# A change to a kernel

A Trainium2 kernel in raw Bass. Each change is traced through the code before it is run; then its result is given, and at the end why.

## The inputs

From the reference program:

~~~python
D_MODEL = 1024
BATCH = 1
SEQ = 512
DEPTH = 1
HEAD_DIM = 64
SWA_HEADS = 8
SWA_KV_HEADS = 2
SWA_WINDOW = 128
DSA_HEADS = 8
DSA_KV_RANK = 128
IDX_HEADS = 8
IDX_DIM = 64
IDX_TOPK_MAX = 256
DSA_QBLOCK = 128
REL_BUCKETS = 32
REL_MAX_DIST = 128
N_SELF_HEADS = SWA_HEADS + DSA_HEADS
MEM_LEN = 256
MEM_HEADS = 4
MEM_HEAD_DIM = D_MODEL // MEM_HEADS
D_FF = 4 * D_MODEL
DN_ALPHA = (2.0 * DEPTH) ** 0.25
DN_BETA = (8.0 * DEPTH) ** -0.25
LN_EPS = 1e-5
NEG_INF = -1e30
IN_SPLITS = (SWA_HEADS * HEAD_DIM,
             SWA_KV_HEADS * HEAD_DIM,
             SWA_KV_HEADS * HEAD_DIM,
             DSA_HEADS * HEAD_DIM,
             DSA_KV_RANK,
             IDX_HEADS * IDX_DIM,
             IDX_DIM,
             IDX_HEADS)
D_IN = sum(IN_SPLITS)
MIX_WIDTH = (SWA_HEADS + DSA_HEADS) * HEAD_DIM
DEPTH_2 = 2
NUM_MIXERS = 4
RMS_EPS = 1e-6
ROPE_THETA = 500000.0
ATTN_BLOCK = 128
SSM_D_INNER = 2 * D_MODEL
SSM_HEAD_DIM = 64
SSM_D_STATE = 128
SSM_N_GROUPS = 8
def setup_inputs(seed=0):
    out = dict(first_inputs(seed))
    for name, value in second_inputs(seed + 1).items():
        if name != "x":
            out[name + "_2"] = value
    return out
def setup_inputs(seed=0):
    import zlib
    import numpy as np
    out = dict(_drawn_inputs(seed))
    spreads = {}
    factors = {'ln_emb_b': 3.269,
     'b_in': 5.532,
     'swa_sinks': 8.0,
     'dsa_kv_norm_g': 7.299,
     'idx_k_ln_g': 5.038,
     'idx_k_ln_b': 8.0,
     'b_o': 4.535,
     'ln1_b': 3.667,
     'xa_bq': 8.0,
     'xa_bkv': 7.695,
     'xa_bo': 4.431,
     'ln2_b': 3.874,
     'b_up': 7.208,
     'b_down': 5.194,
     'ln3_b': 3.869,
     'final_norm_w_2': 2.852,
     'ssm_conv_b_2': 2.93,
     'ssm_D_2': 6.553,
     'ssm_norm_w_2': 3.889,
     'mla_q_norm_w_2': 8.0,
     'mla_kv_norm_w_2': 8.0}
    for name, (base, spread) in spreads.items():
        noise = np.random.default_rng([zlib.crc32(name.encode()), seed]).standard_normal(out[name].shape)
        drawn = base * np.exp(spread * noise) if base else spread * noise
        out[name] = __import__('jax').numpy.asarray(drawn.astype(out[name].dtype))
    for name, factor in factors.items():
        out[name] = (out[name] * factor).astype(out[name].dtype)
    return out
~~~

## The kernel

This version passes the check below. Parts that the changes do not touch are left out, as marked.

~~~python
import concourse.bass as bass
from concourse import mybir
from contextlib import ExitStack
from collections import deque
import numpy as np
F32 = mybir.dt.float32
F32R = mybir.dt.float32r
ACT = mybir.ActivationFunctionType
ALU = mybir.AluOpType
AX = mybir.AxisListType.X
T, D = 512, 1024
ALPHA = 2.0 ** 0.25
# ... lines 13 to 37 left out
        full(key, 8, 256, lambda I, c=cols: _slab(I["w_in"][0], c))
    values((5, 6, 7))
    for key, cols in [("qa", ar(qa, qa + 256)), ("qa", ar(qa + 256, qa + 512)), ("kv", ar(512, 768))]:
        full(key, 8, 256, lambda I, c=cols: _slab(I["w_in"][0], c))
# ... lines 42 to 135 left out
def constants():
    i = np.arange(128)
    f = np.float32
    ident = np.eye(128, dtype=f)
# ... lines 140 to 142 left out
    flip = ident[::-1].copy()
# ... lines 144 to 148 left out
    cst = np.concatenate([ident, tri, stri, causal, flip, cos4, sin4], axis=1)
# ... lines 150 to 161 left out
        self.engine = engine
        self.passed = {}
    def wait_ge(self, sem, n):
        if self.passed.get(sem.name, 0) < n:
            self.passed[sem.name] = n
            self.engine.wait_ge(sem, n)
# ... lines 168 to 192 left out
def program(nc, x, memT, wall, cols, rows, cst, hot, table, wuk, wuv, fin, out, scr):
    ctx = ExitStack()
    with ctx:
        sems = {}
        def S(name):
            if name not in sems:
                sems[name] = ctx.enter_context(nc.semaphore(name))
            return sems[name]
        order = Order({"ps": 8, "tmp": 4, "LG": 3, "QL": 2, "mx": 3, "mb": 3, "XDT": 2, "XDE": 2, "BTK": 2,
                       "CBM": 2, "STT": 3, "GY": 1, "PM": 2, "PMT": 2, "mm": 4})
        def on(sem, *step, i=None):
            return S(sem), order.value(sem, step, i)
# ... lines 205 to 208 left out
        def sb(name, shape, dt=F32, at=None):
            n = 4
            for s in shape[1:]:
                n *= s
            off = top[0] if at is None else at
            if at is None:
                top[0] += (n + 31) // 32 * 32
            assert off + n <= 229344, (name, off + n)
            return nc.alloc_sbuf_tensor_at(name, shape, dt, offset=off)
# ... lines 218 to 228 left out
        rw_at = top[0]
        RW = sb("RW", [128, NROW])
        kt_at = top[0]
        KT = sb("KT", [128, 5 * 128])
        ident, tri, stri, causal, flip = (KT[:, 128 * i:128 * i + 128] for i in range(5))
# ... lines 234 to 238 left out
        stat_at = top[0]
        rstd = sb("rstd", [128, T])
        LNS = sb("LNS", [128, 4, 24])
        top[0] = stat_at + 4096
# ... lines 243 to 260 left out
        SC = [SCB[:, 0:256], SCB[:, 256:640], SCB[:, 640:1152]]
        IW = sb("IW", [128, 4, 8])
        st_at = top[0]
        mxs = [sb(f"mx{i}", [128, 16]) for i in range(3)]
        mbs = [sb("mb0", [128, 32]), sb("mb1", [128, 32]), sb("mb2", [128, 32], at=kt_at + 2048)]
        st = sb("st", [128, 64], at=st_at)
        m8 = sb("m8", [128, 8], at=st_at + 256)
        QLS = [sb("QL0", [128, 4, 128]), sb("QL1", [128, 4, 128], at=b_at + 28672)]
        IQ = sb("IQ", [128, 4, T], at=b_at)
        QB = sb("QB", [128, 4, T], at=b_at + 8192)
        CBT = sb("CBT", [128, T], at=b_at + 24576)
        IKW = sb("IKW", [128, T], at=b_at + 26624)
        IKT = sb("IKT", [128, T], at=b_at + 24576)
        CK = sb("CK", [128, 4, 128], at=b_at + 26624)
        VAT = sb("VAT", [128, T], at=b_at + 28672)
        CT = sb("CT", [128, T], at=b_at + 30720)
        LG = [sb(f"LG{i}", [128, 4, T], at=x_at + 8192 * i) for i in range(3)]
        PT = sb("PT", [128, 4, T], at=x_at + 24576)
        OLAT = sb("OLAT", [128, 8, T], at=pb + 8192)
        WUK = sb("WUK", [128, 4, 128], at=stat_at)
        WUV = sb("WUV", [128, 8, 64], at=stat_at + 2048)
        top[0] = pb
        QX = sb("QX", [128, 8, T])
        PX = sb("PX", [128, 2, 4, 256])
        PXT = sb("PXT", [128, 4, T])
        mxx = sb("mxx", [128, 32])
        top[0] = kv_at
        B2H = sb("B2H", [128, 8, T], F32R)
        B2L = sb("B2L", [128, 8, T], F32R)
        top[0] = kv_at
        DT = sb("DT", [128, 4, 32])
        AA = sb("AA", [128, 4, 32])
        DTE = sb("DTE", [128, 4, 32])
        DEC = sb("DEC", [128, 4, 32])
        negA = sb("negA", [32, 1])
        XS = [sb(f"XS{i}", [128, 2, T]) for i in range(2)]
        BT = [sb(f"BT{i}", [128, T]) for i in range(2)]
        CTs = [sb(f"CTs{i}", [128, T]) for i in range(2)]
        ZS = [sb(f"ZS{i}", [128, 2, T]) for i in range(2)]
        XDT = [sb(f"XDT{i}", [128, 256]) for i in range(2)]
# ... lines 301 to 309 stand in the diff
        ECG = sb("ECG", [128, 4, T - 128])
        STT = [sb(f"STT{i}", [128, 256]) for i in range(3)]
        GY = sb("GY", [128, 2, T])
        top[0] = kv_at
        CS = sb("CS", [128, 2, T])
        QCH = sb("QCH", [128, 5, T], F32R)
        QCL = sb("QCL", [128, 5, T], F32R)
        KR = sb("KR", [128, T], at=stat_at + 2048)
        QC = sb("QC", [128, 5, T], at=top[0])
        QN = [sb(f"QN{i}", [128, 2, T]) for i in range(2)]
        QR = [sb(f"QR{i}", [128, T]) for i in range(2)]
        KN = [sb(f"KN{i}", [128, 2, T], at=b_at + 8192 + 4096 * i) for i in range(2)]
        VV = [sb(f"VV{i}", [128, 4, 256], at=b_at + 24576 + 4096 * i) for i in range(2)]
        ZM = [sb(f"ZM{i}", [128, 2, T]) for i in range(2)]
        PM = [sb(f"PM{i}", [128, T]) for i in range(2)]
        PMT = [sb(f"PMT{i}", [128, 4, 128]) for i in range(2)]
        G = sb("G", [128, D], at=x_at)
        Y = sb("Y", [128, 4, D], at=x_at + 4096)
        mms = [sb(f"mm{i}", [128, 4]) for i in range(4)]
        pools = {"ps": banks, "tmp": tmps, "LG": LG, "QL": QLS, "mx": mxs, "mb": mbs, "XDT": XDT, "XDE": XDE,
                 "BTK": BTK, "CBM": CBM, "STT": STT, "GY": [GY], "PM": PM, "PMT": PMT, "mm": mms}
        def slot(*key):
            i, _, pool = order.place[key]
            return pools[pool][i]
        def taken(e, *key):
            for sem, n in order.place[key][1]:
                e.wait_ge(S(sem), n)
            return slot(*key)
        def f32(ap):
            return ap.bitcast(F32)
        colat = {}
        o = 0
        for name, n, _ in column_list():
            colat[name] = o
            o += n
        def col(name, k=0):
            return C[:, colat[name] + k:colat[name] + k + 1]
        rowat = {}
        o = 0
        for name, n, _ in row_list():
# ... lines 350 to 365 left out
        HALF = (slice(0, 256), slice(256, T))
# ... lines 367 to 473 left out
        def one(signal_n, key, pool, sem, at=0):
# ... lines 475 to 584 left out
        SPEC = {
# ... lines 586 to 599 left out
            "al": lambda e, j: ({"a_al": 8}, []),
            "wuk": lambda: ({}, []),
            "pj": pj_slots,
            "bt0": lambda: ({"p_bt": 1, "d_bt": 21, "a_bt": 12},
                            [("open", ("bc",), "ps"), ("open", ("bi",), "ps"), ("open", ("bt",), "tmp"), ("open", ("ikn",), "tmp"),
                             ("close", ("bi",), [("d_bt", 7)]), ("close", ("bt",), [("a_bt", 10)]), ("close", ("bc",), [("d_bt", 0)])]),
            "bt1": lambda: ({"p_bt": 2, "a_kt": 2},
                            [("open", ("bi1",), "ps"), ("close", ("bi1",), [("a_kt", 1)]), ("close", ("ikn",), [("p_bt", 1)]),
                             ("open", ("bc1",), "ps"), ("close", ("bc1",), [("a_kt", 2)])]),
            "ix": lambda n, h: ({"p_ix": 1, "a_ix": 1, "d_ix": 2 if h == 7 else 1},
                                [("open", ("ix", n, h), "ps"), ("open", ("ixt", n, h), "tmp"),
                                 ("close", ("ix", n, h), [("a_ix", 0)]), ("close", ("ixt", n, h), [("d_ix", 1)])]),
            "tk": lambda n, q: ({"d_tk": 4 + (q == 7)}, []),
            "va": lambda: one({"p_va": 1, "a_va": 1}, ("va",), "ps", "a_va"),
            "sl": swa_logits,
            "dq": lambda n, g: ({"p_dq": 2, "a_dq": 2},
                                [("open", ("QL", n, g), "QL")]
                                + [x for b in range(2) for x in (("open", ("dq", n, g, b), "ps"),
                                                                 ("close", ("dq", n, g, b), [("a_dq", b + 1)]))]),
            "dl": dsa_logits,
            "ex": lambda w, n, g, i: ({"a_ex": 2 if w == "d" else 4 if g else 5}, []),
            "tu": turns,
            "rd": lambda w, n, g: ({"d_rd": 2 if w == "s" else 1}, []),
            "rc": inverses,
            "db": masked_bias,
            "sv": lambda n: ({"p_sv": 1}, [("open", ("sv", n), "ps")]),
            "ss": lambda n: ({"d_ss": 1, "a_ss": 1, "g_ss": 1},
                             [("close", ("sv", n), [("d_ss", 0)]), ("close", ("ri", "s", n, 0), [("a_ss", 0), ("g_ss", 0)])]),
            "do": lambda n, g: ({"p_do": 1}, [("open", ("do", n, g), "ps")]),
            "ds": lambda n, g: ({"d_ds": 1}, [("close", ("do", n, g), [("d_ds", 0)]),
                                              ("close", ("ri", "d", n, g), [("d_ds", 0)])]),
            "mv": lambda u_, j, part: ({"p_mv": 1, "a_vm": 1} if part else {},
                                       [("close", ("mv", u_, j), [("a_vm", 0)])] if part else [("open", ("mv", u_, j), "ps")]),
            "uv": lambda i: ({"p_uv": 1, "a_uv": 1, "d_uv": 1},
                             [("open", ("uv", i), "ps"), ("close", ("uv", i), [("d_uv", 0)])]),
            "cs": lambda h: ({"p_cs": 2, "d_cs": 3}, [("open", ("cs", h, i), "ps") for i in range(2)]),
            "ce": lambda h: ({"a_ce": 4, "d_ce": 5}, [("close", ("cs", h, i), [("a_ce", 2 * i + 2)]) for i in range(2)]),
            "ct": lambda h: ({"p_ct": 2, "d_ct": 1, "a_ct": 1},
                             [("open", ("ct", h, 0), "ps"), ("close", ("ct", h, 0), [("d_ct", 0)]),
                              ("open", ("ct", h, 1), "ps"), ("close", ("ct", h, 1), [("a_ct", 0)])]),
            "cv": lambda h: ({"p_cv": 2, "a_cvv": 2, "d_cvv": 2},
# ... lines 641 to 647 stand in the diff
            "gate": lambda g: ({"a_gate": 6}, []),
            "g0": scan0,
            "g1": scan1,
            "g2": lambda g: ({"d_gy": 4, "a_gs": 2},
                             [("open", ("GY", g), "GY"), ("close", ("y", g, 0), [("d_gy", 1)]), ("open", ("gs", g, 0), "tmp"),
                              ("close", ("y", g, 1), [("d_gy", 3)]), ("open", ("gs", g, 1), "tmp")]),
            "g3": lambda g: ({"p_gv": 2, "a_gr": 2},
                             [("open", ("gv", g), "ps"), ("close", ("gs", g, 0), [("p_gv", 1)]),
                              ("close", ("gs", g, 1), [("p_gv", 2)]), ("open", ("gr", g), "tmp"),
                              ("close", ("gv", g), [("a_gr", 1)])]),
            "g4": lambda g: ({"d_gn": 2, "a_yh": 2, "d_yl": 2},
                             [("close", ("gr", g), [("d_gn", 0)]), ("close", ("GY", g), [("d_yl", 0)])]),
            "cst": lambda: ({}, []),
            "lq": lambda k: ({"a_ls": 1}, [("open", ("ls", k), "tmp")]),
            "lt": latent,
            "kn": lambda p: ({"p_kn": 2, "a_kn": 2},
                             [x for m in range(2) for x in (("open", ("kn", p, m), "ps"),
                                                            ("close", ("kn", p, m), [("a_kn", m + 1)]))]),
            "vv": lambda p, j: one({"p_vv": 1, "a_vv": 1}, ("vv", p, j), "ps", "a_vv"),
            "zs": lambda p: ({"a_zs": 1}, []),
            "qk": mla_logits,
            "pt": mla_turn,
            "pv": mla_values,
            "fg": lambda: ({}, []),
            "ft": lambda tb, c: ({}, [("open", ("fo", tb, c), "ps")]),
            "fo": lambda tb, c: ({"p_fo": 1, "a_fs": 1}, []) if c else ({"p_fo": 1, "a_fs": 1, "d_fb": 2},
                                                                      [("close", ("fo", tb, 0), [("d_fb", 0)])]),
            "fr": lambda tb: ({"a_fr": 2, "a_fn": 1, "d_fn": 1}, [("close", ("fo", tb, 1), [("d_fn", 0)])]),
        }
        def emit(kind, *a):
            order.add((kind, *a), *SPEC[kind](*a))
        at = [0]
        held = []
        def unit_done(lo="g_lo", hold=False):
            at[0] += 1
            u = at[0] + NSPL - 1
            if u < len(units):
                low[u] = lo
                held.append(u)
                if not hold:
                    release()
# ... lines 689 to 1054 left out
        for g in range(1, 8):
            main = group_in(g)
            if g == 1:
# ... lines 1058 to 1061 left out
                emit("dc1")
# ... lines 1063 to 1153 left out
        ALL = slice(0, T)
# ... lines 1155 to 1213 left out
        def tensor_program(e):
            def mm(o_, l, r_, start, stop):
                return nc.tensor.matmul(o_, l, r_, start=start, stop=stop, skip_group_check=True)
            def tr(o_, i_):
                k = i_.shape[0]
                return nc.tensor.transpose(o_, i_, ident[0:k, 0:k])
            def turn(o_, i_, start):
                return nc.tensor.matmul(o_, i_, ident, start=start, stop=False, is_transpose=True, skip_group_check=True)
# ... lines 1222 to 1262 left out
            def pj(u, m, j, part):
# ... lines 1264 to 1268 left out
                c = slice(128 * m, 128 * m + 128)
# ... lines 1270 to 1300 left out
            def to(ep, tb, c):
                u = token_unit(ep, c)
                ts_ = slice(128 * tb, 128 * tb + 128)
# ... lines 1304 to 1333 left out
            def fo(tb, c):
                u = place["mo"][-1]
                ts_ = slice(128 * tb, 128 * tb + 128)
                cs_ = slice(512 * c, 512 * c + 512)
# ... lines 1338 to 1370 left out
            def bt0():
# ... lines 1372 to 1374 left out
                for j in range(4):
                    c = slice(128 * j, 128 * j + 128)
# ... lines 1377 to 1390 left out
            def ix(n, h):
                N = 128 * (n + 1)
                pr = slice(64 * (h % 2), 64 * (h % 2) + 64)
# ... lines 1394 to 1396 left out
                mm(o_[:, 0:N], IQ[pr, h // 2, 128 * n:128 * n + 128], IKT[pr, 0:N], True, True).then_inc(S("p_ix"), 1)
# ... lines 1398 to 1403 left out
            def sl(n, g):
                w = 256 if n else 128
                ks = 128 * (n - 1) if n else 0
                for b in range(2):
                    o_ = taken(e, "sl", n, g, b)
                    e.wait_ge(*on("a_win", *last_part(first["kv"], 1, None)))
                    pr = slice(64 * b, 64 * b + 64)
                    for a in range(2):
                        h = 4 * g + b + 2 * a
                        t = mm(o_[:, a * w:a * w + w], QA[pr, h // 2, 128 * n:128 * n + 128], KA[pr, g, ks:ks + w], True, True)
                    t.then_inc(S("p_lg"), 1)
            def dq(n, g):
                for b in range(2):
# ... lines 1417 to 1419 left out
                    pr = slice(64 * b, 64 * b + 64)
                    for a in range(2):
                        h = 4 * g + b + 2 * a
                        t = mm(o_[:, 128 * a:128 * a + 128], WUK[pr, h // 2, :], QB[pr, h // 2, 128 * n:128 * n + 128], True, True)
# ... lines 1424 to 1443 left out
            def rc(w, n, g):
# ... lines 1445 to 1447 left out
                if w == "s":
                    for i in range(2):
                        at_ = 128 * (2 * g + i)
                        for b in range(2):
                            t = mm(o_[64 * b:64 * b + 64, at_:at_ + 128], small[:, 16 + 4 * g + 2 * i + b:17 + 4 * g + 2 * i + b].to_broadcast([128, 64]),
                                   ident, True, True)
                else:
                    for a in range(4):
                        t = tr(o_[:, 128 * a:128 * a + 128], small[:, 8 + a:9 + a].to_broadcast([128, 128]))
# ... lines 1457 to 1479 left out
            def mv(u_, j, part):
                u = place["wv"][u_]
                h, l = weights(u, 8)
                c = slice(128 * j, 128 * j + 128)
# ... lines 1484 to 1507 left out
                    o_ = taken(e, "cs", h, i)
                    e.wait_ge(*on("a_qx", *last_part(u, 1, 1 if info[u][3] == "in" else None)))
                    for a in range(2):
                        n = 2 * i + a
                        for d in range(2):
                            t = mm(o_[:, 256 * a:256 * a + 256], QX[:, 2 * h + d, 128 * n:128 * n + 128], KM[:, 2 * h + d, :],
                                   d == 0, d == 1)
                    t.then_inc(S("p_cs"), 1)
            def ct(h):
                e.wait_ge(*on("d_ce", "ce", h))
                for j in range(2):
                    o_ = taken(e, "ct", h, j)
                    for n in range(4):
                        t = tr(o_[:, 128 * n:128 * n + 128], PX[:, h % 2, n, 128 * j:128 * j + 128])
                    t.then_inc(S("p_ct"), 1)
            def cv(h):
                for d in range(2):
                    k = 2 * h + d
                    o_ = taken(e, "cv", h, d)
                    e.wait_ge(*on("a_vm", "mv", 3, 1, 1))
                    for j in range(2):
                        e.wait_ge(*on("a_ct" if j else "d_ct", "ct", h))
                        t = mm(o_[:, :], VM[:, j, 128 * k:128 * k + 128], PXT[:, 2 * (h % 2) + j, :], j == 0, j == 1)
                    t.then_inc(S("p_cv"), 1)
            def dc0():
                o_ = taken(e, "dc", 0)
                e.wait_ge(*on("d_dt", *last_part(first["dt"], 0, None)))
                for c in range(4):
                    cc = slice(128 * c, 128 * c + 128)
                    tr(o_[:, 64 * c:64 * c + 32], DTT[:, 1, cc])
                    t = tr(o_[:, 64 * c + 32:64 * c + 64], DTT[:, 0, cc])
                t.then_inc(S("p_dc"), 1)
            def dc1():
                o_ = taken(e, "dc", 1)
                e.wait_ge(*on("d_dc", "dc0"))
                mm(o_[:, 0:128], stri, AA[:, :, :], True, True)
                mm(o_[:, 128:256], on1[:, :], AA[:, :, :], True, True)
                mm(o_[:, 256:384], tri, AA[:, :, :], True, True).then_inc(S("p_dc"), 1)
                o_ = taken(e, "dc", 2)
                for c in range(4):
                    t = mm(o_[0:32, 128 * c:128 * c + 128], AA[:, c, :], tri, True, True)
# ... lines 1549 to 1560 stand in the diff
                o_ = taken(e, "ga", g, c)
                e.wait_ge(*on("a_gate", "gate", g, i=2))
                tr(o_[:, 0:128], xs[:, 0, cc])
                tr(o_[:, 128:256], xs[:, 1, cc])
                e.wait_ge(*on("a_gate", "gate", g, i=3))
                tr(o_[:, 256:384], bt[:, cc]).then_inc(S("p_ga"), 1)
                o_ = taken(e, "cb", g, c)
                e.wait_ge(*on("a_gate", "gate", g, i=4))
                mm(o_[:, 0:128], bt[:, cc], ct_[:, cc], True, True).then_inc(S("p_cb"), 1)
            def g1(g, c):
                cc = slice(128 * c, 128 * c + 128)
                ys = [taken(e, "y", g, a) if c == 0 else slot("y", g, a) for a in range(2)]
                xdt = slot("XDT", g, c)
                e.wait_ge(*on("d_xd", "g0", g, c))
                e.wait_ge(*on("d_es", "g0", g, c))
                if c:
                    e.wait_ge(*on("d_st", "g1", g, c - 1))
                    e.wait_ge(*on("g_ec", "g0", g, c))
                    state = slot("STT", g, c - 1)
                for h in range(4):
                    o_ = ys[h // 2][64 * (h % 2):64 * (h % 2) + 64, cc]
                    t = mm(o_, xdt[:, 64 * h:64 * h + 64], ESG[:, h, cc], True, c == 0)
                    if c:
                        t = mm(o_, state[:, 64 * h:64 * h + 64], ECG[:, h, 128 * c - 128:128 * c], False, True)
                t.then_inc(S("p_y"), 1)
                if c < 3:
                    o_ = taken(e, "st", g, c)
                    e.wait_ge(*on("a_bk", "g0", g, c))
                    e.wait_ge(*on("g_xe", "g0", g, c))
                    mm(o_[:, 0:256], slot("BTK", g, c)[:, :], slot("XDE", g, c)[:, :], True, True).then_inc(S("p_st"), 1)
            def g3(g):
                o_ = taken(e, "gv", g)
                for a in range(2):
                    e.wait_ge(*on("a_gs", "g2", g, i=a + 1))
                    mm(o_[:, :], on256[:, :], slot("gs", g, a)[:, :], a == 0, a == 1).then_inc(S("p_gv"), 1)
            def lt(k0):
                k1 = {0: 3, 3: 5}[k0]
                o_ = taken(e, "lv", k0)
                for k in range(k0, k1):
                    e.wait_ge(*on("a_ls", "lq", k))
                    mm(o_[:, :], on1[:, :], slot("ls", k)[:, :], k == k0, k == k1 - 1).then_inc(S("p_lt"), 1)
            def kn(p):
# ... lines 1603 to 1605 left out
                for m in range(2):
                    o_ = taken(e, "kn", p, m)
                    c = slice(128 * m, 128 * m + 128)
# ... lines 1609 to 1612 left out
            def vv(p, j):
                h, l = weights(unit_of("ukv", p), 2)
                bank = taken(e, "vv", p, j)
                for a in range(2):
                    c = slice(128 * (j + a), 128 * (j + a) + 128)
# ... lines 1618 to 1623 left out
            def qk(p, n):
                i = p % 2
                N = 128 * (n + 1)
                c = slice(128 * n, 128 * n + 128)
# ... lines 1628 to 1635 left out
                for a in range(2):
                    pr = slice(64 * a, 64 * a + 64)
                    mm(outs[a][:, 0:N], QR[i][pr, c], KR[pr, 0:N], False, True).then_inc(S("p_qk"), 1)
# ... lines 1639 to 1647 left out
            def pv(p, n):
                i = p % 2
                c = slice(128 * n, 128 * n + 128)
# ... lines 1651 to 1658 left out
            play(dict(pj=pj, to=to, tp=tp, rb0=rb0, rb1=rb1, sq=sq, bt0=bt0, bt1=bt1, ix=ix, va=va, sl=sl, dq=dq, dl=dl, tu=tu, rc=rc,
                      sv=sv, do=do, mv=mv, uv=uv, cs=cs, ct=ct, cv=cv, dc0=dc0, dc1=dc1, sx=sx, g0=g0, g1=g1, g3=g3, lt=lt,
# ... lines 1661 to 1663 left out
        def scalar_program(e):
            def act(o_, i_, func, bias=0.0, scale=1.0, accum=None):
                if accum is None:
                    return nc.scalar.activation(o_, i_, func, bias=bias, scale=scale)
                return nc.scalar.activation(o_, i_, func, bias=bias, scale=scale, accum_out=accum)
# ... lines 1669 to 1679 left out
            def mem(i):
                ks = slice(4 * i, 4 * i + 4)
                e.wait_ge(S(f"s_m{i}"), 16)
                act(MH[:, ks, :], MEM[:, ks, :], ACT.Copy).then_inc(S("a_mh"), 1)
            def split(u):
# ... lines 1685 to 1690 left out
                for i in range(hi_pieces(u)):
                    if u == 0:
                        e.wait_ge(S("s_raw0" if i > 1 else "s_first"), 16)
                    c = slice(n * i, n * i + n)
                    act(whi[u % NSPL][:, c], raw[u % NRAW][:, c], ACT.Copy).then_inc(S("a_hi"), 1)
            def rb1(i):
                e.wait_ge(*on("p_fl", "rb1", i))
                act(BIAS[:, 2 * i:2 * i + 2, :], slot("fl", i)[:, :].rearrange("p (a b) -> p a b", a=2), ACT.Copy
# ... lines 1699 to 1719 left out
            def fr(tb):
# ... lines 1721 to 1728 left out
                act(Y[:, tb, 0:512], Y[:, tb, 0:512], ACT.Copy, scale=rs_).then_inc(S("a_fn"), 1)
# ... lines 1730 to 1741 left out
            def nm(ep, j, q):
# ... lines 1743 to 1745 left out
                if ep in (0, 1, 2):
                    if ep in PREV:
                        e.wait_ge(*x_last(PREV[ep]))
                    for f in range(2):
                        k = 2 * q + f
                        e.wait_ge(*on("d_n", "nm", ep, j, q, i=f + 1))
                        act(XH[:, k, hs], R[:, k, hs], ACT.Copy).then_inc(S("a_xh"), 1)
                    return
                for k in range(3 * q, min(3 * q + 3, 8)):
                    e.wait_ge(*x_last(PREV[ep]))
                    e.wait_ge(*on("d_n", "nm", ep, j, q, i=k - 3 * q + 1))
                    act(XH[:, k, hs], slot("nt", ep, j, k)[:, 0:256], ACT.Copy).then_inc(S("a_xh"), 1)
# ... lines 1758 to 1764 left out
            def pj(u, m, j, part):
# ... lines 1766 to 1782 left out
                elif key == "kv":
                    for g in range(2):
                        pr, other = slice(64 * g, 64 * g + 64), slice(64 - 64 * g, 128 - 64 * g)
                        act(KA[pr, g, :], ps[pr, :], ACT.Identity, col("b_in", 10)[pr, :]).then_inc(S("a_win"), 1)
                        e.wait_ge(*on("a_win", "pj", u, m, j, part, i=2 * g + 1))
                        act(KA[other, g, :], KA[pr, g, :], ACT.Copy).then_inc(S("a_win"), 1)
# ... lines 1789 to 1807 left out
                elif key == "z":
                    group_free(meta)
                    act(ZS[meta % 2][:, m, :], ps, ACT.Copy).then_inc(S("a_z"), 1)
# ... lines 1811 to 1820 left out
                elif key == "cq":
                    k = 2 * (u - first["cq"]) + m
                    latent_free()
                    act(QC[:, k, :], ps, ACT.Copy).then_inc(S("a_qc"), 1)
                elif key == "uq":
                    pair_free(meta)
                    act(QN[meta % 2][:, m, :], ps, ACT.Copy).then_inc(S("a_qn"), 1)
                elif key == "mz":
# ... lines 1829 to 1832 left out
                    act(ZM[meta % 2][:, m, :], ps, ACT.Copy).then_inc(S("a_mz"), 1)
# ... lines 1834 to 1846 left out
            def bt0():
# ... lines 1848 to 1856 left out
                for j in range(4):
                    c = slice(128 * j, 128 * j + 128)
# ... lines 1859 to 1863 left out
            def bt1():
                e.wait_ge(*on("p_bt", "bt1", i=1))
                e.wait_ge(*on("d_bt", "bt0"))
                act(IKT[:, :], slot("bi1")[:, :], ACT.Copy).then_inc(S("a_kt"), 1)
                e.wait_ge(*on("p_bt", "bt1"))
                act(CT[:, :], slot("bc1")[:, :], ACT.Copy).then_inc(S("a_kt"), 1)
# ... lines 1870 to 1874 left out
            def va():
                e.wait_ge(*on("p_va", "va"))
                act(VA[:, :, :], slot("va")[:, :].rearrange("p (j c) -> p j c", j=4), ACT.Copy).then_inc(S("a_va"), 1)
# ... lines 1878 to 1891 left out
            def tu(w, n, g):
                for j in range(key_blocks(w, n)):
# ... lines 1894 to 1897 left out
                    act(PT[:, (2 * g if w == "s" else 0) + j, :], slot("tu", w, n, g, j)[:, :], ACT.Copy).then_inc(S("a_tu"), 1)
            def rc(w, n, g):
# ... lines 1900 to 1904 left out
                act(buf[:, :], slot("rc", *key)[:, :], ACT.Copy).then_inc(S("a_rc"), 1)
            def ss(n):
                e.wait_ge(*on("d_ss", "ss", n))
                act(BH[:, 0:4, 128 * n:128 * n + 128], slot("ri", "s", n, 0)[:, :].rearrange("p (k q) -> p k q", k=4), ACT.Copy
                    ).then_inc(S("a_ss"), 1)
            def dq(n, g):
                ql = taken(e, "QL", n, g)
                for b in range(2):
                    e.wait_ge(*on("p_dq", "dq", n, g, i=b + 1))
                    act(ql[:, b:b + 3:2, :], slot("dq", n, g, b)[:, 0:256].rearrange("p (a s) -> p a s", a=2), ACT.Copy,
                        scale=0.125).then_inc(S("a_dq"), 1)
            def mv(u_, j, part):
                if part:
                    e.wait_ge(*on("p_mv", "mv", u_, j, part))
                    act(VM[:, j, 256 * u_:256 * u_ + 256], slot("mv", u_, j)[:, 0:256], ACT.Copy).then_inc(S("a_vm"), 1)
            def uv(i):
                e.wait_ge(*on("p_uv", "uv", i))
                act(BH[:, 4 + i, :], slot("uv", i)[:, :], ACT.Copy).then_inc(S("a_uv"), 1)
            def ce(h):
                m, nm_, sm = (mxx[:, 12 * (h % 2) + 4 * i:12 * (h % 2) + 4 * i + 4] for i in range(3))
                e.wait_ge(*on("d_cs", "cs", h))
                if h > 1:
                    e.wait_ge(*on("p_ct", "ct", h - 2))
                for n in range(4):
                    act(PX[:, h % 2, n, :], slot("cs", h, n // 2)[:, 256 * (n % 2):256 * (n % 2) + 256], ACT.Exp, nm_[:, n:n + 1],
                        1.0 / 16, sm[:, n:n + 1]).then_inc(S("a_ce"), 1)
            def ct(h):
                e.wait_ge(*on("p_ct", "ct", h))
                if h > 1:
                    e.wait_ge(*on("p_cv", "cv", h - 2))
                act(PXT[:, 2 * (h % 2) + 1, :], slot("ct", h, 1)[:, :], ACT.Copy).then_inc(S("a_ct"), 1)
            def cv(h):
                for d in range(2):
                    k = 2 * h + d
                    e.wait_ge(*on("p_cv", "cv", h, i=d + 1))
                    act(BH[:, k, :], slot("cv", h, d)[:, :], ACT.Identity, col("xa_bkv", 8 + k)).then_inc(S("a_cvv"), 1)
            def dc1():
                o_ = slot("dc", 1)
                e.wait_ge(*on("p_dc", "dc1", i=1))
                for d, i in ((DTE, 0), (DEC, 1)):
                    act(d[:, :, :], o_[:, 128 * i:128 * i + 128].rearrange("p (c h) -> p c h", c=4), ACT.Exp).then_inc(S("a_dc"), 1)
# ... lines 1946 to 1953 stand in the diff
                act(ESG[:, h, :], ESG[:, h, :], ACT.Exp).then_inc(S("a_sx"), 1)
            def gate(g):
                i = g % 2
                ups = first_of("xs", g), first_of("bc", g)
                mode = None if g else 1
                for m in range(2):
                    e.wait_ge(*on("d_cv", *last_part(ups[0], m, mode)))
                    act(XS[i][:, m, :], XS[i][:, m, :], ACT.Silu).then_inc(S("a_gate"), 1)
                for m, d in enumerate((BT, CTs)):
                    e.wait_ge(*on("d_cv", *last_part(ups[1], m, mode)))
                    act(d[i][:, :], d[i][:, :], ACT.Silu).then_inc(S("a_gate"), 1)
                e.wait_ge(*on("a_z", *last_part(first_of("z", g), 1, None)))
                for m in range(2):
                    act(ZS[i][:, m, :], ZS[i][:, m, :], ACT.Silu).then_inc(S("a_gate"), 1)
                exp_table()
            def g0(g, c):
                if c == 3:
                    return
                btk = taken(e, "BTK", g, c)
                e.wait_ge(*on("d_xd", "g0", g, c))
                act(btk[:, :], slot("ga", g, c)[:, 256:384], ACT.Copy).then_inc(S("a_bk"), 1)
            def g2(g):
                for a in range(2):
                    buf = taken(e, "gs", g, a)
                    e.wait_ge(*on("d_gy", "g2", g, i=2 * a + 2))
                    act(buf[:, :], slot("GY", g)[:, a, :], ACT.Square).then_inc(S("a_gs"), 1)
            def g3(g):
                buf = taken(e, "gr", g)
                e.wait_ge(*on("p_gv", "g3", g))
                rsqrt(buf[:, :], slot("gv", g)[:, :], EPS2, "a_gr", ("g3", g)).then_inc(S("a_gr"), 1)
            def g4(g):
                for a in range(2):
                    k = (2 * g + a) % 8
                    e.wait_ge(*on("d_gn", "g4", g, i=a + 1))
                    if g > 3:
                        e.wait_ge(*on("p_pj", *last_part(first["so"] + 3, 1, None)))
                    act(BH[:, k, :], slot("GY", g)[:, a, :], ACT.Copy).then_inc(S("a_yh"), 1)
            def lq(k):
                buf = taken(e, "ls", k)
                u = first["cq"] + k // 2
                e.wait_ge(*on("a_qc", *last_part(u, k % 2, 1 if info[u][3] == "in" else None)))
                act(buf[:, :], QC[:, k, :], ACT.Square).then_inc(S("a_ls"), 1)
            def lt(k0):
# ... lines 1997 to 2000 left out
                for k in range(k0, k1):
                    e.wait_ge(*on("d_ln2", "lt", k0, i=k - k0 + 1))
                    act(QCH[:, k, :], QC[:, k, :], ACT.Copy).then_inc(S("a_qh"), 1)
            def kn(p):
                pair_free(p)
                for m in range(2):
                    e.wait_ge(*on("p_kn", "kn", p, i=m + 1))
                    act(KN[p % 2][:, m, :], slot("kn", p, m)[:, :], ACT.Copy).then_inc(S("a_kn"), 1)
            def vv(p, j):
                e.wait_ge(*on("p_vv", "vv", p, j))
                act(VV[p % 2][:, j:j + 2, :], slot("vv", p, j)[:, :].rearrange("p (a s) -> p a s", a=2), ACT.Copy
# ... lines 2012 to 2023 left out
            def pt(p, n):
                pmt = taken(e, "PMT", p, 1, n)
                e.wait_ge(*on("p_pt", "pt", p, n))
                act(pmt[:, 0:n + 1, :], slot("pt", p, 1, n)[:, 0:128 * n + 128].rearrange("p (j q) -> p j q", q=128), ACT.Copy
                    ).then_inc(S("a_pt"), 1)
            def pv(p, n):
# ... lines 2030 to 2032 left out
                for a in range(2):
                    k = (2 * p + a) % 4
                    e.wait_ge(*on("d_og", "pv", p, n, i=a + 1))
                    act(BH[:, k, :], slot("og", p, a)[:, :], ACT.Copy).then_inc(S("a_oh"), 1)
# ... lines 2037 to 2041 left out
            play(dict(init=init, mem=mem, split=split, rb1=rb1, sq=sq, rs=rs, ap=ap, nm=nm, al=al, pj=pj, bt0=bt0, bt1=bt1, ix=ix, va=va,
                      ex=ex, tu=tu, rc=rc, ss=ss, dq=dq, mv=mv, uv=uv, ce=ce, ct=ct, cv=cv, dc1=dc1, sx=sx,
                      gate=gate, g0=g0, g2=g2, g3=g3, g4=g4, lq=lq, lt=lt, kn=kn, vv=vv, zs=zs, qk=qk, pt=pt, pv=pv, fo=fo, fr=fr))
        def vector_program(e):
# ... lines 2046 to 2055 left out
            def mem(i):
                ks = slice(4 * i, 4 * i + 4)
                e.wait_ge(S(f"s_m{i}"), 16)
                e.wait_ge(*on("a_mh", "mem", i))
                tt(ML[:, ks, :], MEM[:, ks, :], f32(MH[:, ks, :]), ALU.subtract).then_inc(S("d_ml"), 1)
            def split(u):
# ... lines 2062 to 2064 left out
                for i in range(pieces(u)):
                    c = slice(n * i, n * i + n)
                    e.wait_ge(*hi_of(u, n * i + n))
                    tt(wlo[u % NSPL][:, c], raw[u % NRAW][:, c], f32(whi[u % NSPL][:, c]), ALU.subtract).then_inc(S("d_lo"), 1)
# ... lines 2069 to 2094 left out
            def ap(ep, tb):
# ... lines 2096 to 2100 left out
                ts(buf, before_norm(ep, tb, 1), mean, rs_, ALU.subtract, ALU.mult).then_inc(S("d_ap"), 1)
            def nm(ep, j, q):
                hs = span(j)
                if ep in (0, 1, 2, "f"):
# ... lines 2105 to 2110 left out
                    for f in range(2 if ep != "f" else 0):
# ... lines 2112 to 2114 left out
                        tt(XL[:, k, hs], R[:, k, hs], f32(XH[:, k, hs]), ALU.subtract).then_inc(S("d_xl"), 1)
                    return
                def low_part(k):
                    e.wait_ge(*on("a_xh", "nm", ep, j, k // 3, i=k % 3 + 1))
                    tt(XL[:, k, hs], slot("nt", ep, j, k)[:, 0:256], f32(XH[:, k, hs]), ALU.subtract).then_inc(S("d_xl"), 1)
# ... lines 2120 to 2127 left out
            def pj(u, m, j, part):
# ... lines 2129 to 2144 left out
                elif key == "up":
# ... lines 2146 to 2151 left out
                    tt(hidden(c)[1][:, k, :], buf[:, :], f32(hidden(c)[0][:, k, :]), ALU.subtract).then_inc(S("d_hid"), 1)
# ... lines 2153 to 2162 left out
                elif key == "dt":
# ... lines 2164 to 2169 left out
                    ts(u_, u_, 1.0, None, ALU.subtract).then_inc(S("d_dt"), 1)
# ... lines 2171 to 2207 left out
            def bt0():
# ... lines 2209 to 2232 left out
                for j in range(4):
                    c = slice(128 * j, 128 * j + 128)
# ... lines 2235 to 2340 left out
                tt(buf[:, :], slot("sv", n)[:, :], buf[:, :], ALU.mult).then_inc(S("d_ss"), 1)
            def ds(n, g):
                e.wait_ge(*on("p_do", "do", n, g))
                e.wait_ge(*on("a_rc", "rc", "d", n, g))
                olat_free(e)
                tt(OLAT[:, 4 * g:4 * g + 4, 128 * n:128 * n + 128], slot("do", n, g)[:, :].rearrange("p (a q) -> p a q", a=4),
                   slot("ri", "d", n, g)[:, :].rearrange("p (a q) -> p a q", a=4), ALU.mult).then_inc(S("d_ds"), 1)
            def uv(i):
                e.wait_ge(*on("a_uv", "uv", i))
                tt(BL[:, 4 + i, :], slot("uv", i)[:, :], f32(BH[:, 4 + i, :]), ALU.subtract).then_inc(S("d_uv"), 1)
            def cs(h):
                m, nm_, sm = (mxx[:, 12 * (h % 2) + 4 * i:12 * (h % 2) + 4 * i + 4] for i in range(3))
                if h > 1:
                    e.wait_ge(*on("d_ce", "ce", h - 2))
                for i in range(2):
                    e.wait_ge(*on("p_cs", "cs", h, i=i + 1))
                    peak(m[:, 2 * i:2 * i + 2], slot("cs", h, i)[:, :].rearrange("p (a s) -> p a s", a=2)).then_inc(S("d_cs"), 1)
                e.wait_ge(*on("d_cs", "cs", h, i=2))
                ts(nm_, m, -1.0 / 16, None, ALU.mult).then_inc(S("d_cs"), 1)
            def ce(h):
                sm = mxx[:, 12 * (h % 2) + 8:12 * (h % 2) + 12]
                e.wait_ge(*on("a_ce", "ce", h))
                nc.vector.reciprocal(sm, sm).then_inc(S("d_ce"), 1)
                e.wait_ge(*on("d_ce", "ce", h, i=1))
                for n in range(4):
                    ts(PX[:, h % 2, n, :], PX[:, h % 2, n, :], sm[:, n:n + 1], None, ALU.mult).then_inc(S("d_ce"), 1)
            def ct(h):
                e.wait_ge(*on("p_ct", "ct", h, i=1))
                if h > 1:
                    e.wait_ge(*on("p_cv", "cv", h - 2))
                cp(PXT[:, 2 * (h % 2), :], slot("ct", h, 0)[:, :]).then_inc(S("d_ct"), 1)
            def cv(h):
                for d in range(2):
                    k = 2 * h + d
                    e.wait_ge(*on("a_cvv", "cv", h, i=d + 1))
                    stt(BL[:, k, :], slot("cv", h, d)[:, :], col("xa_bkv", 8 + k), f32(BH[:, k, :]), ALU.add, ALU.subtract
                        ).then_inc(S("d_cvv"), 1)
            def dc0():
                v = slot("dc", 0)[:, 0:256].rearrange("p (c b h) -> p c b h", c=4, b=2)
                e.wait_ge(*on("p_dc", "dc0"))
# ... lines 2381 to 2388 stand in the diff
                e.wait_ge(*on("p_sx", "sx", g, h))
                e.wait_ge(*on("a_dc", "dc1"))
                if g:
                    e.wait_ge(*on("p_y", "g1", g - 1, 3))
                for c in range(4):
                    cc = slice(128 * c, 128 * c + 128)
                    ts(ESG[:, h, cc], o_[:, cc], ACUM[:, c, hd:hd + 1], 0.0, ALU.subtract, ALU.min).then_inc(S("d_sx"), 1)
            def wide(ap, h, n):
                return ap.unsqueeze(2).to_broadcast([128, h, n])
            def heads(ap):
                return ap[:, :].rearrange("p (h d) -> p h d", h=4)
            def g0(g, c):
                hs = slice(4 * g, 4 * g + 4)
                cc = slice(128 * c, 128 * c + 128)
                xdt = taken(e, "XDT", g, c)
                e.wait_ge(*on("p_ga", "g0", g, c))
                tt(heads(xdt), slot("ga", g, c)[:, 0:256].rearrange("p (h d) -> p h d", h=4), wide(DT[:, c, hs], 4, 64), ALU.mult
                   ).then_inc(S("d_xd"), 1)
                cbm = taken(e, "CBM", g, c)
                e.wait_ge(*on("p_cb", "g0", g, c))
                tt(cbm[:, :], slot("cb", g, c)[:, 0:128], tri, ALU.mult).then_inc(S("d_cb"), 1)
                es = ESG[:, :, cc]
                e.wait_ge(*on("a_sx", "sx", g, 3))
                e.wait_ge(*on("d_cb", "g0", g, c))
                tt(es, es, cbm[:, :].unsqueeze(1).to_broadcast([128, 4, 128]), ALU.mult).then_inc(S("d_es"), 1)
            def g1(g, c):
                if c == 3:
                    return
                o_ = slot("st", g, c)
                new = taken(e, "STT", g, c)
                if c == 0:
                    e.wait_ge(*on("p_st", "g1", g, c))
                    cp(new[:, :], o_[:, 0:256]).then_inc(S("d_st"), 1)
                    return
                e.wait_ge(*on("d_st", "g1", g, c - 1))
                e.wait_ge(*on("p_st", "g1", g, c))
                old = slot("STT", g, c - 1)
                for h in range(4):
                    hc = slice(64 * h, 64 * h + 64)
                    t = stt(new[:, hc], old[:, hc], DEC[:, c, 4 * g + h:4 * g + h + 1], o_[:, hc], ALU.mult, ALU.add)
# ... lines 2429 to 2438 left out
            def g4(g):
# ... lines 2440 to 2443 left out
                for a in range(2):
                    k = (2 * g + a) % 8
                    e.wait_ge(*on("a_yh", "g4", g, i=a + 1))
                    tt(BL[:, k, :], gy[:, a, :], f32(BH[:, k, :]), ALU.subtract).then_inc(S("d_yl"), 1)
            def lt(k0):
# ... lines 2449 to 2454 left out
                for k in range(k0, k1):
                    e.wait_ge(*on("a_qh", "lt", k0, i=k - k0 + 1))
                    tt(QCL[:, k, :], QC[:, k, :], f32(QCH[:, k, :]), ALU.subtract).then_inc(S("d_ql"), 1)
            def qk(p, n):
                N = 128 * (n + 1)
                c = slice(128 * n, 128 * n + 128)
# ... lines 2461 to 2480 left out
            def pv(p, n):
# ... lines 2482 to 2489 left out
                for a in range(2):
                    k = (2 * p + a) % 4
                    e.wait_ge(*on("a_oh", "pv", p, n, i=a + 1))
                    tt(BL[:, k, :], slot("og", p, a)[:, :], f32(BH[:, k, :]), ALU.subtract).then_inc(S("d_ol"), 1)
            play(dict(mem=mem, split=split, rb0=rb0, st=st_, ap=ap, nm=nm, pj=pj, bt0=bt0, ix=ix, tk=tk, sl=sl, dl=dl, rd=rd,
                      tu=tu, ss=ss, ds=ds, uv=uv, cs=cs, ce=ce, ct=ct, cv=cv, dc0=dc0, dc1=dc1, sx=sx, g0=g0, g1=g1,
                      g2=g2, g4=g4, lt=lt, qk=qk, pt=pt, pv=pv, fo=fo, fr=fr))
        def pool_program(e):
# ... lines 2498 to 2502 left out
            def split(u):
# ... lines 2504 to 2506 left out
                for i in range(pieces(u)):
                    e.wait_ge(*hi_of(u, n * i + n))
                    for half in range(2):
                        c = slice(n * i + n // 2 * half, n * i + n // 2 * (half + 1))
                        t = tt(wlo[u % NSPL][:, c], raw[u % NRAW][:, c], f32(whi[u % NSPL][:, c]), ALU.subtract)
# ... lines 2512 to 2521 left out
            def ss(n):
                e.wait_ge(*on("a_ss", "ss", n))
                c = slice(128 * n, 128 * n + 128)
                tt(BL[:, 0:4, c], slot("ri", "s", n, 0)[:, :].rearrange("p (k q) -> p k q", k=4), f32(BH[:, 0:4, c]), ALU.subtract
                   ).then_inc(S("g_ss"), 1)
            def g0(g, c):
                hs = slice(4 * g, 4 * g + 4)
                cc = slice(128 * c, 128 * c + 128)
                if c < 3:
                    xde = taken(e, "XDE", g, c)
                    e.wait_ge(*on("d_xd", "g0", g, c))
                    tt(xde[:, :].rearrange("p (h d) -> p h d", h=4), slot("XDT", g, c)[:, :].rearrange("p (h d) -> p h d", h=4),
                       DTE[:, c, hs].unsqueeze(2).to_broadcast([128, 4, 64]), ALU.mult).then_inc(S("g_xe"), 1)
                if c:
# ... lines 2536 to 2538 left out
                    tt(ec, ec, CTs[g % 2][:, cc].unsqueeze(1).to_broadcast([128, 4, 128]), ALU.mult).then_inc(S("g_ec"), 1)
            play(dict(init=init, split=split, db=db, ss=ss, g0=g0))
        memory = memT.rearrange("(k p) t -> p k t", p=128)
        def sync_program(e):
# ... lines 2543 to 2592 left out
            def fr(tb):
                for c in range(2):
                    cs_ = slice(512 * c, 512 * c + 512)
# ... lines 2596 to 2626 left out
    I = {k: np.asarray(v) for k, v in inputs.items()}
# ... lines 2628 to 2649 left out
~~~

## The check

Each version is built for the chip and then run in the instruction-level simulator with its race detector on. The run must end, and the outputs must be finite and agree with the reference within bounds. A version can fail by a data race, a semaphore race, a deadlock, NaN or inf, wrong values, a read of memory that it has not written, or a refusal by the build. The simulator fills memory that was never written with NaN and refuses most reads of bytes that still belong to an earlier tile.

## Change 1, to the kernel above

~~~diff
--- before.py
+++ after.py
@@ -301,9 +301,8 @@
         XDE = [sb(f"XDE{i}", [128, 256]) for i in range(2)]
         BTK = [sb("BTK0", [128, 128], at=rw_at + 128), sb("BTK1", [128, 128])]
         CBM = [sb(f"CBM{i}", [128, 128]) for i in range(2)]
-        IDR = sb("IDR", [32, 32], F32R, at=rw_at)
-        ACH = sb("ACH", [32, T], F32R, at=stat_at)
-        ACL = sb("ACL", [32, T], F32R, at=stat_at + 2048)
+        IDR = sb("IDR", [128, 32], F32R, at=rw_at)
+        ACS = sb("ACS", [128, T], F32R, at=stat_at)
         ACUM = sb("ACUM", [128, 4, 32], at=kt_at + 2048)
         DTT = sb("DTT", [32, 6, T], at=top[0])
         ESG = sb("ESG", [128, 4, T])
@@ -641,7 +640,7 @@
                              [x for d in range(2) for x in (("open", ("cv", h, d), "ps"),
                                                             ("close", ("cv", h, d), [("d_cvv", d + 1)]))]),
             "dc0": lambda: one({"p_dc": 1, "d_dc": 2}, ("dc", 0), "ps", "d_dc"),
-            "dc1": lambda: ({"p_dc": 2, "a_dc": 5, "d_dc": 1},
+            "dc1": lambda: ({"p_dc": 2, "a_dc": 9, "d_dc": 2},
                             [("open", ("dc", 1), "ps"), ("close", ("dc", 1), [("a_dc", 3)]),
                              ("open", ("dc", 2), "ps"), ("close", ("dc", 2), [("d_dc", 0)])]),
             "sx": lambda g, h: one({"p_sx": 1, "d_sx": 4, "a_sx": 2}, ("sx", g, h), "ps", "a_sx", 1),
@@ -1549,12 +1548,11 @@
                 t.then_inc(S("p_dc"), 1)
             def sx(g, h):
                 hd = 4 * g + h
-                one_ = IDR[:, hd:hd + 1].to_broadcast([32, 128])
+                pr = slice(64 * (h % 2), 64 * (h % 2) + 64)
                 o_ = taken(e, "sx", g, h)
                 e.wait_ge(*on("a_dc", "dc1"))
                 e.wait_ge(*on("d_dc", "dc1"))
-                mm(o_[:, :], one_, ACH[:, :], True, False)
-                mm(o_[:, :], one_, ACL[:, :], False, True).then_inc(S("p_sx"), 1)
+                mm(o_[:, :], IDR[pr, hd:hd + 1].to_broadcast([64, 128]), ACS[pr, :], True, True).then_inc(S("p_sx"), 1)
             def g0(g, c):
                 xs, bt, ct_ = XS[g % 2], BT[g % 2], CTs[g % 2]
                 cc = slice(128 * c, 128 * c + 128)
@@ -1946,8 +1944,10 @@
                 act(ACUM[:, :, :], o_[:, 256:384].rearrange("p (c h) -> p c h", c=4), ACT.Copy).then_inc(S("a_dc"), 1)
                 e.wait_ge(*on("p_dc", "dc1"))
                 e.wait_ge(*on("d_xl", "nm", "r0", 1, 2))
-                act(ACH[:, :], slot("dc", 2)[0:32, :], ACT.Copy).then_inc(S("a_dc"), 1)
-                act(IDR[:, :], ident[0:32, 0:32], ACT.Copy).then_inc(S("a_dc"), 1)
+                for r in (0, 64):
+                    act(ACS[r:r + 32, :], slot("dc", 2)[0:32, :], ACT.Copy).then_inc(S("a_dc"), 1)
+                for r in range(0, 128, 32):
+                    act(IDR[r:r + 32, :], ident[r:r + 32, r:r + 32], ACT.Copy).then_inc(S("a_dc"), 1)
             def sx(g, h):
                 e.wait_ge(*on("d_sx", "sx", g, h))
                 act(ECG[:, h, :], slot("sx", g, h)[:, 128:T], ACT.Exp).then_inc(S("a_sx"), 1)
@@ -2381,8 +2381,10 @@
                 cp(DT[:, :, :], v[:, :, 0, :]).then_inc(S("d_dc"), 1)
                 cp(AA[:, :, :], v[:, :, 1, :]).then_inc(S("d_dc"), 1)
             def dc1():
-                e.wait_ge(*on("a_dc", "dc1", i=4))
-                tt(ACL[:, :], slot("dc", 2)[0:32, :], f32(ACH[:, :]), ALU.subtract).then_inc(S("d_dc"), 1)
+                for i in range(2):
+                    e.wait_ge(*on("a_dc", "dc1", i=4 + i))
+                    tt(ACS[32 + 64 * i:64 + 64 * i, :], slot("dc", 2)[0:32, :], f32(ACS[0:32, :]), ALU.subtract
+                       ).then_inc(S("d_dc"), 1)
             def sx(g, h):
                 hd = 4 * g + h
                 o_ = slot("sx", g, h)
~~~

### Trace

1. The hunks, in order.
- Allocation: `IDR` grows from [32, 32] to [128, 32] F32R at `rw_at`. `ACH` and `ACL` become one `ACS` [128, T] F32R at `stat_at`.
- `SPEC["dc1"]`: `a_dc` 5 to 9, `d_dc` 1 to 2. The pool entries `("dc", 1)` and `("dc", 2)` keep their closes.
- PE `sx`: two K=32 matmuls become one with K=64 on partitions `64 * (h % 2)` onward.
- ScalarE `dc1`: two copies of `slot("dc", 2)` go into `ACS` at 0 and 64, and four identity copies go into `IDR`.
- VectorE `dc1`: two subtracts go into `ACS[32:64]` and `ACS[96:128]`, on waits `i=4` and `i=5`.

2. Bytes. `IDR` takes 32 * 4 = 128 bytes per partition, `rw_at` to `rw_at + 128`. `BTK0` starts at `rw_at + 128`, so they abut without overlap. `ACS` takes 512 * 4 = 2048 bytes, `stat_at` to `stat_at + 2048`, the range `ACH` had and exactly the range of `rstd`. The bytes `ACL` held are no longer touched. No `top[0]` advances, so there is no space question.

3. Do the new partitions overwrite live data? `IDR` and `ACS` now cover partitions 32 to 127 of `RW` and `rstd`. The ScalarE writes follow `e.wait_ge(*on("d_xl", "nm", "r0", 1, 2))`, as the old ones did. The VectorE writes follow `a_dc` 4, hence that same wait. `rstd` is declared [128, T] and `RW` [128, NROW], so a reader spanning the partitions would have been exposed by the old 32-partition write as well. The individual `RW` and `rstd` readers are in omitted lines. Nothing printed shows a later reader.

4. Counts. ScalarE `dc1` increments `a_dc` for DTE (1), DEC (2), ACUM (3), `ACS[0:32]` (4), `ACS[64:96]` (5), and `IDR` at r = 0, 32, 64, 96 (6, 7, 8, 9). That is 9, as declared. VectorE increments `d_dc` twice, as declared. The close `("dc", 1), [("a_dc", 3)]` still names the ACUM read. The close `("dc", 2), [("d_dc", 0)]` names the last `d_dc`. The second subtract waits for `a_dc` step 5, so both ScalarE reads of that bank are complete by then. Slot reuse is safe.

5. Is every byte `sx` reads written? For h even, `pr` is 0:64: `ACS[0:32]` high, `ACS[32:64]` low. For h odd, `pr` is 64:128: `ACS[64:96]` high, `ACS[96:128]` low. `IDR[r:r+32, :]` gets `ident[r:r+32, r:r+32]`, a diagonal block and therefore a 32x32 identity, for each r. The PE waits for the last `a_dc` and last `d_dc` of `dc1`. All rows are written and ordered.

6. Values. First trip, g=0 h=0, hd=0: column 0 of `IDR[0:64]` is one at rows 0 and 32, so the product is high[0] + low[0]. Middle, g=3 h=1, hd=13: rows 64+13 and 96+13 select high[13] + low[13]. Last, g=7 h=3, hd=31: rows 95 and 127. These equal the old two-pass sum. The low half at 96:128 subtracts `f32(ACS[0:32, :])`, a copy of the same source as `ACS[64:96]`, so it matches.

7. PE legality. Both operands start at partition 0 or 64 with 64 rows, a valid row-tile position. The output is 128 partitions by 512 fp32, one bank. Could the h=0 and h=1 row tiles collide in a bank? Each `sx` opens its own `ps` slot through `taken(e, "sx", g, h)`, and h=0's slot closes only after its ScalarE reads. Two live slots are different banks. With `start=True, stop=True` nothing carries over.

8. Vector and Scalar legality. `ACS[64:96]` written from PSUM partitions 0:32 moves 32 lanes between quadrant starts. The subtract has one PSUM and one SBUF input, within the one-PSUM-input limit given by the Trainium skill's page "PSUM — Partial Sum Buffer". There is only one SBUF tensor input, so the two-quadrant hang rule has no case here.

9. Who reads the `("dc", 2)` bank, and when? ScalarE issues, with no wait between them:
`act(ACS[r:r + 32, :], slot("dc", 2)[0:32, :], ACT.Copy)` for r=0, then r=64.
VectorE runs `e.wait_ge(*on("a_dc", "dc1", i=4 + i))` and then `tt(ACS[32 + 64 * i:...], slot("dc", 2)[0:32, :], ...)`.
At i=0 the wait is met by step 4, the end of the r=0 copy. The r=64 copy (step 5) is then next on ScalarE and reads PSUM partitions 0:32, all 512 columns. VectorE's first subtract reads the same bank and the same partitions. No semaphore stands between ScalarE step 5 and VectorE step 1: ScalarE waits on no `d_dc`, and VectorE waits only for 4.

10. Is read against read a conflict? The "PSUM — Partial Sum Buffer" page of the Trainium skill states that two engines on one bank and quadrant at once raise `PSUM_COLLISION`, reads against reads included, and that colliding reads return wrong data. The old code avoided it: after `ACH` (step 4) the only remaining ScalarE instruction was `act(IDR[:, :], ident[0:32, 0:32], ...)`, an SBUF read.

11. Does the rest of the kernel order such reads? ScalarE `g0` waits for `d_xd` before reading `slot("ga", g, c)[:, 256:384]`, columns that VectorE never writes. ScalarE `sx` waits for `d_sx` before exponentiating `slot("sx", g, h)` into `ECG`, likewise. `cv` has VectorE wait for ScalarE's read of each bank, and `ct` gives each engine its own bank. Step 9 breaks this pattern.

12. Does timing hide it? The r=64 copy becomes eligible when the r=0 copy ends, which is also when VectorE is released. Each handles 512 elements per lane, hundreds of nanoseconds. If VectorE is idle they overlap. If VectorE arrives late they may miss each other, yet remain unordered. The second subtract waits for 5, and the remaining ScalarE work reads `ident` in SBUF, so that one is clean.

13. Weighing. Counts, coverage, values and tile positions close on printed lines. The one fault is the unordered pair on the `("dc", 2)` bank: ScalarE's copy into `ACS[64:96]` against VectorE's subtract into `ACS[32:64]`. It occurs in `dc1`, before any `sx`. The forecast is a PSUM bank conflict between two accesses that nothing orders. The remaining doubt is whether the detector reports a pair of reads.

Verdict before the run: it fails with a data race (chance of passing: 17 in 100).

### Result

The version failed with a data race.

~~~text
PsumBankConflict: PSUM bank conflict (core 0): DVE READ(ps0) and the earlier Activation READ(ps0) both use PSUM bank 0, partitions 0-31, and nothing orders them: the earlier instruction is Activation instruction #580 and engine DVE is only synchronized with Activation instructions through #579.
Prior Instruction I-11887 : ACT Activation out=[dt.float32r@ACS_145_set+32768:[[512, 32], [1, 512]]] in=[dt.float32@ps0_set:[[512, 32], [1, 512]], 0, 1, 0] func=ActivationFunctionType.Copy  update:S[a_dc]++1
Current Instruction I-14622 : DVE TensorTensor wait:S[a_dc]>=4 out=[dt.float32r@ACS_145_set+16384:[[512, 32], [1, 512]]] in=[dt.float32@ps0_set:[[512, 32], [1, 512]], dt.float32@ACS_145_set:[[512, 32], [1, 512]]] op=AluOpType.subtract  update:S[d_dc]++1
~~~

## Trying a fix

Step 9 found this: Activation #580 is the r=64 copy, `a_dc` step 5, while the DVE subtract's wait `S[a_dc]>=4` covers only #579; both read ps0, partitions 0-31. The first subtract needs `i=5`, which orders it after both copies and leaves ScalarE unblocked.

~~~diff
--- before.py
+++ after.py
@@ -2383,5 +2383,5 @@
             def dc1():
                 for i in range(2):
-                    e.wait_ge(*on("a_dc", "dc1", i=4 + i))
+                    e.wait_ge(*on("a_dc", "dc1", i=5))
                     tt(ACS[32 + 64 * i:64 + 64 * i, :], slot("dc", 2)[0:32, :], f32(ACS[0:32, :]), ALU.subtract
                        ).then_inc(S("d_dc"), 1)
~~~

Step 5 follows both ScalarE copies, so each VectorE read of the bank comes after them, and the later identity copies read only SBUF. No count or allocation changes, and ScalarE waits for no `d_dc`, so no deadlock arises. The wait that repeats in the loop is dropped by the printed `wait_ge`. The remaining risk is a fault hidden until now, such as an earlier reader of partitions 32 to 127 at `stat_at` or `rw_at`. It looks small beside the cure. Chance of passing: 87 in 100.

The patched version passed the check.

The run confirms that waiting for `a_dc` step 5 orders the accesses for the detector, and no hidden fault appeared; the patched version was not run on a chip. It cures the fault: both subtracts now follow both ScalarE reads of the bank. The change is kept whole. All that is given up is the overlap of the first subtract with the r=64 copy, which was the fault itself.

## Why change 1 failed

The rule, from the message and the page that step 10 names: two engines on one bank and quadrant need an order, even read against read. Before the change the same wait, `i=4`, named ScalarE's last read of the bank, so it was enough. A chip would be harmed too when the reads overlap: that page measures ScalarE-read with VectorE-read raising the error, with wrong data. Not run here.

The trace in hindsight. Steps 9 and 10 decided it, and the message confirms their pair and wait value.

Step 2 is false: "The bytes `ACL` held are no longer touched". `WUV` and `KR` are placed at `stat_at + 2048`; only `ACL`'s own use is gone.

Step 12 is false: the r=64 copy "becomes eligible when the r=0 copy ends". No wait separates them, and the Trainium skill's "ScalarE: Activation LUTs" page has back-to-back ACTIVATEs overlapping by about 93 ns, so it may start earlier.

Step 3 rested on left-out readers of `RW` and `rstd`, and guessed that the old 32-partition write would have exposed them. The patched version keeps the wider `IDR` and `ACS` and passed, which settles that for the simulator.

To carry over. When a change adds a second read of a PSUM bank on one engine, check that every one of those reads is ordered, before or after, against the other engine's accesses to the same bank and quadrant, even if both engines only read. Where the other engine comes second, its wait must cover the last of those reads, not the first.
